# A change to a kernel

A Trainium2 kernel in Tile for eight cores. Each change is traced through the code before it is run; then its result is given, and at the end why.

## The inputs

From the reference program:

~~~python
D_MODEL = 1024
BATCH = 1
SEQ = 2048
DEPTH = 1
PLE_DIM = 256
RWKV_HEADS = 8
RWKV_HEAD_DIM = 64
RWKV_WIDTH = RWKV_HEADS * RWKV_HEAD_DIM
DECAY_LORA = 64
AAA_LORA = 64
MV_LORA = 32
GATE_LORA = 128
LNX_EPS = 64e-5
SWA_Q_HEADS = 8
SWA_KV_HEADS = 2
SWA_HEAD_DIM = 64
SWA_GROUP = SWA_Q_HEADS // SWA_KV_HEADS
SWA_WIDTH = SWA_Q_HEADS * SWA_HEAD_DIM
SWA_KV_WIDTH = SWA_KV_HEADS * SWA_HEAD_DIM
WINDOW = 128
BLOCK = 128
ATTN_SCALE = 1.0 / math.sqrt(SWA_HEAD_DIM)
REL_BUCKETS = 32
REL_MAX_DIST = 128
MIX_WIDTH = RWKV_WIDTH + SWA_WIDTH
D_FF = 4 * D_MODEL
NORM_EPS = 1e-6
RWKV_COLS = 3 * RWKV_WIDTH + DECAY_LORA + AAA_LORA + GATE_LORA
SWA_COLS = SWA_WIDTH + 2 * SWA_KV_WIDTH
IN_COLS = RWKV_COLS + SWA_COLS
kernel_name = "hymba_rwkv7_swa_sink_hybrid"
_drawn_inputs = setup_float32
def setup_float32(seed: int = 0) -> dict:
    key = jax.random.key(0)
    ks = iter(jax.random.split(key, 40))
    f32 = jnp.float32
    def nrm(shape, scale):
        return jax.random.normal(next(ks), shape, f32) * scale
    def gain(shape):
        return 1.0 + nrm(shape, 0.05)
    L, Lm1 = DEPTH, DEPTH - 1
    return {
        "x": nrm((BATCH, SEQ, D_MODEL), 1.0),
        "p": nrm((DEPTH, BATCH, SEQ, PLE_DIM), 1.0),
        "norm_mix_g": gain((L, D_MODEL)),
        "w_in": nrm((L, D_MODEL, IN_COLS), D_MODEL ** -0.5),
        "mu_shift": jax.random.uniform(next(ks), (L, RWKV_COLS), f32),
        "w0": jax.random.uniform(next(ks), (L, RWKV_WIDTH), f32, -5.0, 0.0),
        "w_up": nrm((L, DECAY_LORA, RWKV_WIDTH), 0.1),
        "a0": nrm((L, RWKV_WIDTH), 0.1),
        "a_up": nrm((L, AAA_LORA, RWKV_WIDTH), 0.5 * AAA_LORA ** -0.5),
        "g_up": nrm((L, GATE_LORA, RWKV_WIDTH), GATE_LORA ** -0.5),
        "vres_down": nrm((Lm1, D_MODEL, MV_LORA), D_MODEL ** -0.5),
        "mu_vres": jax.random.uniform(next(ks), (Lm1, MV_LORA), f32),
        "v0": 1.0 + nrm((Lm1, RWKV_WIDTH), 0.1),
        "vres_up": nrm((Lm1, MV_LORA, RWKV_WIDTH), 0.5 * MV_LORA ** -0.5),
        "k_k": 0.85 + nrm((L, RWKV_WIDTH), 0.05),
        "k_a": 1.0 + nrm((L, RWKV_WIDTH), 0.05),
        "r_k": nrm((L, RWKV_HEADS, RWKV_HEAD_DIM), 0.1),
        "lnx_g": gain((L, RWKV_WIDTH)),
        "lnx_b": nrm((L, RWKV_WIDTH), 0.01),
        "sinks": nrm((L, SWA_Q_HEADS), 1.0),
        "rel_bias": nrm((REL_BUCKETS, SWA_Q_HEADS), 0.5),
        "w_out": nrm((L, MIX_WIDTH, D_MODEL), MIX_WIDTH ** -0.5),
        "norm_mlp_g": gain((L, D_MODEL)),
        "w_ff_up": nrm((L, D_MODEL, D_FF), D_MODEL ** -0.5),
        "w_ff_down": nrm((L, D_FF, D_MODEL), D_FF ** -0.5),
        "ple_proj": nrm((L, PLE_DIM, D_MODEL), PLE_DIM ** -0.5),
        "ple_norm_g": gain((L, D_MODEL)),
        "ple_gate": nrm((L, D_MODEL, D_MODEL), D_MODEL ** -0.5),
        "final_norm_g": gain((D_MODEL,)),
    }
def setup_float32(seed=0):
    import zlib
    import numpy as np
    out = dict(_drawn_inputs(seed))
    spreads = {}
    factors = {'w_up': 3.183,
     'a0': 3.799,
     'k_k': 14.715,
     'k_a': 2.73,
     'lnx_g': 3.455,
     'lnx_b': 30.276,
     'sinks': 8.0,
     'ple_norm_g': 3.36,
     'rel_bias': 3.228}
    for name, (base, spread) in spreads.items():
        noise = np.random.default_rng([zlib.crc32(name.encode()), seed]).standard_normal(out[name].shape)
        drawn = base * np.exp(spread * noise) if base else spread * noise
        out[name] = __import__('jax').numpy.asarray(drawn.astype(out[name].dtype))
    for name, factor in factors.items():
        out[name] = (out[name] * factor).astype(out[name].dtype)
    return out
def setup_inputs():
    return {k: jnp.asarray(v).astype(jnp.bfloat16) for k, v in setup_float32(0).items()}
~~~

## The kernel

This version passes the check below. Parts that the changes do not touch are left out, as marked.

~~~python
import math
from contextlib import ExitStack
import ml_dtypes
import numpy as np
import concourse.bass as bass
from concourse import mybir
F32 = mybir.dt.float32
BF = mybir.dt.bfloat16
ACT = mybir.ActivationFunctionType
OP = mybir.AluOpType
AX = mybir.AxisListType
GROUPS = [list(range(8))]
# ... lines 13 to 16 left out
def _constants():
# ... lines 18 to 20 left out
    ident = np.eye(128)
    center = ident - same64 / 64.0
# ... lines 23 to 39 left out
    flag = np.zeros((8, 2), np.float32)
    flag[1:, 0] = 1.0
    flag[0, 1] = NEG
    return big.astype(ml_dtypes.bfloat16), hot2.astype(ml_dtypes.bfloat16), flag
def kernel(tc, ins, outs):
# ... lines 45 to 50 left out
    pid = nc.sync.partition_id()
    V, S, G, PE = nc.vector, nc.scalar, nc.gpsimd, nc.tensor
# ... lines 53 to 60 left out
    ):
        pools = {}
        def bank(name="b", dt=F32, tag=None):
            tag, bufs = pools[tag or pools["tag"]]
            return pools["pool"].tile([128, 512] if dt == F32 else [128, 1024], dt, name=name, tag=tag, bufs=bufs)
# ... lines 66 to 68 left out
        rp = rwx.enter_context(tc.sbuf_pool(name="rw", bufs=1))
        pools["pool"] = rwx.enter_context(tc.psum_pool(name="ps1", bufs=1))
        pools.update(prep=("prep", 2), sol=("sol", 4), swa=("swa", 2))
        slx = ExitStack()
# ... lines 73 to 79 stand in the diff
        mmk, ndk, adk, aok, scanm, flip = cb[:, 384:512], cb[:, 512:640], cb[:, 640:768], cb[:, 768:896], cb[:, 896:1152], cb[:, 1152:1280]
        flag = kp.tile([128, 2], F32, name="flag")
        pr = kp.tile([58, 128], BF, name="pr")
# ... lines 83 to 85 left out
        for nm, n in rows:
# ... lines 87 to 94 left out
        wtiles = [wp.tile([128, 8, 512], BF, name=f"win{i}", tag="w8k") for i in range(5)]
        order = [1536, 0, 512, 1024, 256, 768, 1280, 2304, 1792, 2048]
        wcol = {}
        win_d = ins["w_in"][0].rearrange("(k p) c -> p k c", p=128)
        def load_win(gi):
            c = order[gi]
            t = wtiles[gi // 2][:, :, (gi % 2) * 256 : (gi % 2) * 256 + 256]
# ... lines 102 to 108 stand in the diff
        snk = rp.tile([128, 8], BF, name="snk")
        pin = rp.tile([128, 2, 256], BF, name="pin")
        gple = rp.tile([128, 1024], BF, name="gple")
        gfin = kp.tile([128, 1024], BF, name="gfin")
        wple = rp.tile([128, 2, 1024], BF, name="wple")
# ... lines 114 to 120 stand in the diff
        row(S, "w0")
        nc.sync.dma_start(out=flag[:], in_=flag_d[bass.ds(pid, 1), :].to_broadcast([128, 2]))
        row(G, "a0")
        row(G, "k_k")
        row(G, "k_a")
        row(G, "r_k")
        load_win(0)
        load_win(1)
        row(nc.sync, "lnx_g")
# ... lines 130 to 137 stand in the diff
            load_win(gi)
        nc.sync.dma_start(out=hot[:], in_=hot_d[:, :])
        nc.sync.dma_start(out=rb[0:32, :], in_=ins["rel_bias"][:, :])
        nc.sync.dma_start(out=snk[:], in_=ins["sinks"][0:1, :].to_broadcast([128, 8]))
        nc.sync.dma_start(out=pin[:], in_=ins["p"][0, 0][bass.ds(pid * 256, 256), :].rearrange("(t p) f -> p t f", p=128))
        nc.sync.dma_start(out=wple[:], in_=ins["ple_proj"][0].rearrange("(k p) f -> p k f", p=128))
        nc.sync.dma_start(out=gple[:], in_=ins["ple_norm_g"][0:1, :].to_broadcast([128, 1024]))
# ... lines 145 to 152 left out
        wg_d = ins["ple_gate"][0].rearrange("(k p) f -> p k f", p=128)
        wout = [stream(wp, "w8k", wout_d, False, i, 5) for i in range(2)]
        wup = [stream(wp, "w8k", wup_d, False, i, 5) for i in range(3)]
        prm = kp.tile([128, 58], F32, name="prm")
        pb = bank("prb", BF, tag="sol")
        PE.transpose(pb[:, 0:58], pr[:], ident[0:58, 0:58])
# ... lines 159 to 167 stand in the diff
        o1 = off["mu_shift"]
        V.tensor_scalar(out=prx[:, 0:14], in0=prm[:, o1 : o1 + 14], scalar1=-1.0, scalar2=1.0, op0=OP.mult, op1=OP.add)
        o1 = off["w0"]
        V.tensor_scalar(out=prx[:, 14:22], in0=prm[:, o1 : o1 + 8], scalar1=0.5, scalar2=None, op0=OP.mult)
        o1 = off["k_a"]
        V.tensor_scalar(out=prx[:, 22:26], in0=prm[:, o1 : o1 + 4], scalar1=0.5, scalar2=None, op0=OP.mult)
        V.tensor_scalar(out=prx[:, 26:30], in0=prm[:, o1 : o1 + 4], scalar1=-0.5, scalar2=1.0, op0=OP.mult, op1=OP.add)
        rkm = rp.tile([128, 4, 128], BF, name="rkm")
        for j in range(4):
            V.tensor_scalar(out=rkm[:, j], in0=ones, scalar1=par("r_k", j), scalar2=None, op0=OP.mult)
# ... lines 178 to 192 stand in the diff
            for t in (1, 2, 0):
                V.tensor_scalar(out=dg[:, t], in0=ident, scalar1=rs[:, t : t + 1], scalar2=None, op0=OP.mult)
            hT = rp.tile([128, 8, 384], BF, name="hT")
            for k in range(8):
                b = bank("hTb", tag=("sol", "swa")[k % 2])
# ... lines 198 to 211 left out
            xwa = rp.tile([128, 256], BF, name="xwa")
            xg = rp.tile([128, 256], BF, name="xg")
            proj(12, xwa[:])
            S.activation(out=xwa[0:64, :], in_=xwa[0:64, :], func=ACT.Tanh)
            proj(13, xg[:])
            S.activation(out=xg[:], in_=xg[:], func=ACT.Tanh, scale=0.5)
# ... lines 218 to 231 stand in the diff
            Z = rp.tile([128, 5, 4, 128], BF, name="Z")
            XK = rp.tile([128, 4, 4, 128], BF, name="XK")
            zero = rp.tile([128, 512], BF, name="zero")
            V.memset(zero[:], 0.0)
            V.memset(UV[:], 0.0)
            V.memset(Z[:, 0], 0.0)
            id4 = ident.unsqueeze(1).to_broadcast([128, 4, 128])
            idr = rp.tile([128, 4, 64], BF, name="idr")
# ... lines 240 to 253 left out
            def m4(out, lhsT, rhs, start=True, stop=True):
                for c in range(4):
                    PE.matmul(out[:, c * 128 : c * 128 + 128], lhsT=lhsT[:, c], rhs=rhs[:, c], start=start, stop=stop, skip_group_check=True)
            def v4(b):
                return b[:].rearrange("p (j t) -> p j t", j=4)
            cnt = [0]
            def evict(out, in_):
                cnt[0] += 1
                if cnt[0] % 2:
# ... lines 263 to 293 stand in the diff
                G.tensor_scalar(out=th[:], in0=th[:], scalar1=1.0, scalar2=-c2, op0=OP.add, op1=OP.mult)
                V.tensor_tensor_scan(out=L[:], data0=scanm, data1=th[:], initial=0.0, op0=OP.mult, op1=OP.add)
                S.activation(out=Pc[:], in_=L[:], func=ACT.Exp)
                S.activation(out=Pi[:], in_=L[:], func=ACT.Exp, scale=-1.0)
                S.activation(out=ch(Pp[:])[:, :, 1:64], in_=ch(L[:])[:, :, 0:63], func=ACT.Exp)
                S.activation(out=Pend[:, j], in_=ch(L[:])[:, :, 63], func=ACT.Exp)
                S.activation(out=sq[:], in_=kT[:], func=ACT.Square, scale=par("k_k", j))
                bs = bank("ss_b")
                for tb in range(2):
                    PE.matmul(bs[:, tb * 2 : tb * 2 + 2], lhsT=sq[:, tb * 128 : tb * 128 + 128], rhs=ones[:, 0:128:64], start=True, stop=True, skip_group_check=True)
                rf = sp.tile([128, 4], F32, name="rnf", bufs=2)
# ... lines 305 to 314 stand in the diff
                G.tensor_mul(out=AR[:, j, :, 0, :], in0=ch(kn[:]), in1=ch(Pp[:]))
                G.tensor_mul(out=AR[:, j, :, 1, :], in0=ch(rT[:]), in1=ch(Pc[:]))
                V.tensor_scalar(out=tmp2[:], in0=taT[:], scalar1=-0.5, scalar2=-0.5, op0=OP.mult, op1=OP.add)
                V.tensor_mul(out=tmp2[:], in0=tmp2[:], in1=Pi[:])
                for h in range(2):
# ... lines 320 to 367 stand in the diff
                    for h in range(2):
                        q = half[h]
# ... lines 370 to 400 stand in the diff
                PE.matmul(b[0:8, 0:384], lhsT=rb[:], rhs=hot[:, i * 384 : i * 384 + 384], start=True, stop=True)
                V.tensor_copy(out=wv8[:, i * 384 : i * 384 + 384], in_=b[0:8, 0:384])
            G.dma_start(out=wd[:, :], in_=wv8[:])
            biasN = rp.tile([128, 8, 256], BF, name="biasN")
            biasT = rp.tile([128, 2, 8, 128], BF, name="biasT")
# ... lines 406 to 416 stand in the diff
                ms.append(front(j))
            for nm, lt, rh, add in chain_steps:
                for j in range(4):
                    m = ms[j]
                    if nm == "X0":
# ... lines 422 to 427 stand in the diff
                back(j)
            qT = rp.tile([128, 4, 256], BF, name="qT")
            for j in range(4):
                b = bank("q_b", tag="swa")
                w = wcol[1792 + j * 128]
                for k in range(8):
                    PE.matmul(b[:, 0:256], lhsT=w[:, k], rhs=hT[:, k, 128:384], start=(k == 0), stop=(k == 7))
                S.mul(out=qT[:, j], in_=b[:, 0:256], mul=0.125)
            kTT = rp.tile([128, 2, 384], BF, name="kTT")
            wk, wv = wcol[2304], wcol[2432]
            b = bank("k_b", tag="swa")
# ... lines 439 to 449 stand in the diff
            for t in range(3):
                for k in range(8):
                    PE.matmul(b[:, t * 128 : t * 128 + 128], lhsT=hT[:, k, t * 128 : t * 128 + 128], rhs=wv[:, k], start=(k == 0), stop=(k == 7))
            S.copy(out=va[:, :, :, 0:64], in_=b[:, 0:384].rearrange("p (t g d) -> p t g d", t=3, g=2))
            nmx = rp.tile([128, 2, 2, 4], BF, name="nmx")
# ... lines 455 to 471 stand in the diff
            for tb in range(2):
                V.tensor_sub(out=esk[:, tb], in0=nmx[:, tb], in1=nsk[:])
            S.activation(out=esk[:], in_=esk[:], func=ACT.Exp)
            swT = kp.tile([128, 4, 256], BF, name="swT")
# ... lines 476 to 491 stand in the diff
                    for j in range(4):
                        for kb in range(2):
                            PE.matmul(b[:, j * 66 : j * 66 + 65], lhsT=PT[:, kb, h, j * 128 : j * 128 + 128], rhs=va[:, tb + kb, j // 2, 0:65], start=(kb == 0), stop=(kb == 1))
                    b3 = b[:, 0:264].rearrange("p (j t) -> p j t", j=4)
                    den = rp.tile([128, 4], F32, name="den", bufs=2)
                    V.tensor_add(out=den[:], in0=b3[:, :, 64], in1=esk[:, tb, h])
# ... lines 498 to 512 left out
            er = kp.tile([128, 2], F32, name="er")
            for tb in range(2):
                bs = []
                for n in range(2):
                    b = bank("e_b", tag="swa")
                    for k in range(2):
                        PE.matmul(b[:], lhsT=pT[:, k, tb * 128 : tb * 128 + 128], rhs=wple[:, k, n * 512 : n * 512 + 512], start=(k == 0), stop=(k == 1))
# ... lines 520 to 547 stand in the diff
            for h in range(2):
                q = slice(h * 64, h * 64 + 64)
                b = bank("mt_b", tag="sol")
                for j in range(4):
                    PE.matmul(b[q, j * 64 : j * 64 + 64], lhsT=Z[q, 4, j, 64:128], rhs=ident[q, q], start=True, stop=True)
                evict(snd[q, :, 64:128], b[q, 0:256].rearrange("p (j t) -> p j t", j=4))
            with tc.collective(replica_groups=GROUPS, shared_outs=[allz[:]], sems=1) as cc:
# ... lines 555 to 572 stand in the diff
                for h in range(2):
                    q = slice(h * 64, h * 64 + 64)
                    b = bank("sp_b", tag="sol")
                    PE.matmul(b[q, 0:256], lhsT=ident[q, q], rhs=allz[q, r, :, 0:64], start=True, stop=r == 0, skip_group_check=True)
# ... lines 577 to 585 left out
            V.tensor_copy(out=S0[:], in_=Sp[:, bass.ds(pv, 1)].squeeze(1))
            for h in range(2):
                q = slice(h * 64, h * 64 + 64)
                for tb in range(2):
                    for j in range(4):
# ... lines 591 to 609 stand in the diff
        dbg("yT", yT[:])
# ... lines 611 to 613 left out
        with tc.sbuf_pool(name="ff", bufs=1) as fp, tc.psum_pool(name="ps2", bufs=1) as pools["pool"]:
# ... lines 615 to 703 left out
~~~

## The check

Each version is built for the chip and then run in the instruction-level simulator with its race detector on. The run must end, and the outputs must be finite and agree with the reference within bounds. A version can fail by a data race, a semaphore race, a deadlock, NaN or inf, wrong values, a read of memory that it has not written, or a refusal by the build. The simulator fills memory that was never written with NaN and refuses most reads of bytes that still belong to an earlier tile. Tile gives a tile its slot at its first write; tiles of one tag take their slots in the order in which the code first writes them, while other ready work may be reordered; a deadlock over slots is found when the kernel is built. The race detector takes semaphore waits and drains, with what follows from them, as order. Queue order serves between TensorE's matmuls and transposes, except in the row-tile case below; on another engine it does not order a compute instruction's write after an earlier compute instruction's read, whatever the distance. It also counts as data races, when nothing orders them, two engines on one PSUM bank and 32-partition quadrant, reads included; two matmuls from different row tiles of one tiling mode into one bank and quadrant; and two Pool instructions in which different Q7 cores both read or both write the same 16 partitions, the cores being counted from each operand's start partition. A wait on an engine's compute instruction covers its earlier compute instructions. Most reads of SBUF or PSUM bytes last written under another tensor's name are refused, padding included.

## Change 1, to the kernel above

~~~diff
--- before.py
+++ after.py
@@ -73,7 +73,10 @@
         sp = slx.enter_context(tc.sbuf_pool(name="solve", bufs=1))
         use("prep")
         xin = kp.tile([128, 2, 1024], BF, name="xin")
-        xh = sp.tile([128, 1024], BF, name="xh")
+        W = rp.tile([128, 2, 4, 4, 128], BF, name="W")
+        BK = rp.tile([128, 4, 4, 2, 64], BF, name="BK")
+        AR = rp.tile([128, 4, 4, 2, 64], BF, name="AR")
+        xh = W[:, 0, 0:2].rearrange("p a c t -> p (a c t)")
         xd = ins["x"][0]
         cb = kp.tile([128, 1280], BF, name="cb")
         ident, center, ones = cb[:, 0:128], cb[:, 128:256], cb[:, 256:384]
@@ -102,7 +105,8 @@
             nc.sync.dma_start(out=t, in_=win_d[:, :, c : c + 256])
             for half in range(2):
                 wcol[c + 128 * half] = t[:, :, half * 128 : half * 128 + 128]
-        lw = rp.tile([128, 512], BF, name="lw")
+        lw = rp.tile([128, 2, 512], BF, name="lw")
+        V.memset(lw[:], 0.0)
         gup = rp.tile([128, 512], BF, name="gup")
         hot = rp.tile([33, 768], BF, name="hot")
         rb = rp.tile([33, 8], BF, name="rb")
@@ -114,7 +118,7 @@
         V.memset(rb[:], NEG)
         for t in range(2):
             nc.sync.dma_start(out=xin[:, t], in_=xd[bass.ds(pid * 256 + t * 128, 128), :])
-        nc.sync.dma_start(out=xh[:], in_=xd[bass.ds((pid * 256 + 1920) % 2048, 128), :])
+        nc.sync.dma_start(out=xh, in_=xd[bass.ds((pid * 256 + 1920) % 2048, 128), :])
         S.dma_start(out=cb[:], in_=big_d[:, :])
         row(S, "norm_mix_g")
         row(S, "mu_shift")
@@ -130,8 +134,8 @@
         row(nc.sync, "lnx_b")
         row(nc.sync, "norm_mlp_g")
         load_win(2)
-        nc.sync.dma_start(out=lw[0:64, :], in_=ins["w_up"][0])
-        nc.sync.dma_start(out=lw[64:128, :], in_=ins["a_up"][0])
+        nc.sync.dma_start(out=lw[0:64, 0], in_=ins["w_up"][0])
+        nc.sync.dma_start(out=lw[64:128, 1], in_=ins["a_up"][0])
         nc.sync.dma_start(out=gup[:], in_=ins["g_up"][0])
         load_win(3)
         for gi in range(4, 10):
@@ -159,9 +163,22 @@
         V.tensor_copy(out=prm[:], in_=pb[:, 0:58])
         nhalf = kp.tile([128, 8], F32, name="nhalf")
         V.memset(nhalf[:], -0.5)
-        def rstd(out, in_, eps):
-            G.tensor_scalar(out=out, in0=in_, scalar1=eps, scalar2=None, op0=OP.add)
-            G.tensor_tensor(out=out, in0=out, in1=nhalf[:, 0 : out.shape[1]], op=OP.pow)
+        nw = kp.tile([128, 3, 16], F32, name="nw")
+        I32 = mybir.dt.int32
+        def rstd(out, in_, eps, scale=1.0):
+            n = out.free_size() if hasattr(out, "free_size") else int(np.prod(out.shape[1:]))
+            x, y, t = (nw[:, i, 0:n] for i in range(3))
+            V.tensor_scalar(out=x, in0=in_, scalar1=eps, scalar2=None, op0=OP.add)
+            V.tensor_scalar(out=y.bitcast(I32), in0=x.bitcast(I32), scalar1=1, scalar2=None, op0=OP.logical_shift_right)
+            V.tensor_scalar(out=y.bitcast(I32), in0=y.bitcast(I32), scalar1=-1.0, scalar2=float(0x5F3759DF), op0=OP.mult, op1=OP.add)
+            for it in range(3):
+                V.scalar_tensor_tensor(out=t, in0=y, scalar=-0.5, in1=y, op0=OP.mult, op1=OP.mult)
+                V.tensor_mul(out=t, in0=t, in1=x)
+                if it == 2 and scale != 1.0:
+                    V.tensor_scalar(out=t, in0=t, scalar1=1.5, scalar2=scale, op0=OP.add, op1=OP.mult)
+                    V.tensor_mul(out=out, in0=t, in1=y)
+                else:
+                    V.scalar_tensor_tensor(out=out if it == 2 else y, in0=t, scalar=1.5, in1=y, op0=OP.add, op1=OP.mult)
         def par(nm, i):
             return prm[:, off[nm] + i : off[nm] + i + 1]
         prx = kp.tile([128, 40], F32, name="prx")
@@ -178,15 +195,15 @@
         if True:
             ss = kp.tile([128, 3], F32, name="ss")
             rs = kp.tile([128, 3], F32, name="rs")
-            junk = sp.tile([128, 1024], BF, name="junk")
+            junk = BK[:, 0:2].rearrange("p a c b t -> p (a c b t)")
             dg = sp.tile([128, 3, 128], BF, name="dg")
-            xs = [xh[:], xin[:, 0], xin[:, 1]]
+            xs = [xh, xin[:, 0], xin[:, 1]]
             for t in (1, 2, 0):
                 if t == 2:
-                    jv = sp.tile([128, 1024], BF, name="jv")
-                    V.scalar_tensor_tensor(out=jv[:], in0=xs[t], scalar=1.0 / 1024.0, in1=xs[t], op0=OP.mult, op1=OP.mult, accum_out=ss[:, t : t + 1])
+                    jv = AR[:, 0:2].rearrange("p a c b t -> p (a c b t)")
+                    V.scalar_tensor_tensor(out=jv, in0=xs[t], scalar=1.0 / 1024.0, in1=xs[t], op0=OP.mult, op1=OP.mult, accum_out=ss[:, t : t + 1])
                 else:
-                    S.activation(out=junk[:], in_=xs[t], func=ACT.Square, scale=1.0 / 32.0, accum_out=ss[:, t : t + 1])
+                    S.activation(out=junk, in_=xs[t], func=ACT.Square, scale=1.0 / 32.0, accum_out=ss[:, t : t + 1])
             rstd(rs[:, 1:3], ss[:, 1:3], 1e-6)
             rstd(rs[:, 0:1], ss[:, 0:1], 1e-6)
             V.tensor_mul(out=rs[:, 0:1], in0=rs[:, 0:1], in1=flag[:, 0:1])
@@ -218,14 +235,11 @@
             V.tensor_scalar(out=xg[:], in0=xg[:], scalar1=0.5, scalar2=0.5, op0=OP.mult, op1=OP.add)
             vT = rp.tile([128, 4, 256], BF, name="vT")
             Pend = rp.tile([128, 4, 4], F32, name="Pend")
-            BK = rp.tile([128, 4, 4, 2, 64], BF, name="BK")
-            AR = rp.tile([128, 4, 4, 2, 64], BF, name="AR")
             E = rp.tile([128, 4, 256], BF, name="E")
             Fb = rp.tile([128, 4, 256], BF, name="Fb")
             GT = rp.tile([128, 4, 4, 64], BF, name="GT")
             BKT = rp.tile([128, 4, 4, 128], BF, name="BKT")
             UV = rp.tile([128, 2, 4, 4, 64], BF, name="UV")
-            W = rp.tile([128, 2, 4, 4, 128], BF, name="W")
             Rf = rp.tile([128, 4, 4, 64], BF, name="Rf")
             idp = rp.tile([128, 4, 4, 64], BF, name="idp")
             Rg = rp.tile([128, 4, 256], BF, name="Rg")
@@ -263,31 +277,52 @@
                     V.tensor_copy(out=out, in_=in_)
                 else:
                     S.copy(out=out, in_=in_)
-            tags = dict(AD="t1", N4="t1", D4="t1", D1="t2", A4="t2", ET="t2", N2="t3", D3="t3", X0="t3", A2="t4", A8="t4", X1="t4", D2="t5", X2="t5", AO="t6", X3="t6")
+            tags = dict(AD="t1", A4="t1", ET="t1", N2="t3", X0="t3", X3="t3", A2="t4", X1="t4", AO="t6", X2="t6")
+            D4t = [sp.tile([128, 4, 128], BF, name=f"D4{c}") for c in range(4)]
+            for c in range(4):
+                G.memset(D4t[c][:], 0.0)
             def sol(name):
                 return sp.tile([128, 4, 128], BF, name=name, tag=tags[name], bufs=4)
             def step(name, lhsT, rhs, add=None, out=None):
                 b = bank(name + "_b", tag="sol")
+                m4(b, lhsT, rhs)
+                t = sol(name)[:] if out is None else out
                 if add is not None:
-                    PE.matmul(b[:], lhsT=ident, rhs=add[:].rearrange("p j t -> p (j t)"), start=True, stop=False, skip_group_check=True)
-                m4(b, lhsT, rhs, start=add is None, stop=True)
-                t = sol(name)[:] if out is None else out
-                evict(t, v4(b))
+                    V.tensor_add(out=t, in0=v4(b), in1=add)
+                else:
+                    S.copy(out=t, in_=v4(b))
+                return t
+            def cstep(name, lhsT, rhs, add=None, block=None):
+                b = bank(name + "_b", tag="sol")
+                for c in range(4):
+                    PE.matmul(b[:, c * 64 : c * 64 + 64], lhsT=lhsT[:, c], rhs=rhs[:, c], start=True, stop=True, skip_group_check=True)
+                b4 = b[:, 0:256].rearrange("p (j t) -> p j t", j=4)
+                if block is not None:
+                    for h in range(2):
+                        q = half[h]
+                        V.tensor_add(out=block[q, :, q], in0=b4[q], in1=add[q])
+                    return block[:]
+                t = sp.tile([128, 4, 64], BF, name=name, tag="c" + name, bufs=4)[:]
+                if add is not None:
+                    V.tensor_add(out=t, in0=b4, in1=add)
+                else:
+                    S.copy(out=t, in_=b4)
                 return t
             half = [slice(0, 64), slice(64, 128)]
             def prep(j):
                 def tt(name, dt=BF):
                     return sp.tile([128, 256], dt, name=name, bufs=2)
-                rT, kT, taT, Pc, Pi, sq, kn, k2, tmp, tmp2 = (tt(n) for n in ("rT", "kT", "taT", "Pc", "Pi", "sq", "kn", "k2", "tmp", "tmp2"))
+                rT, kT, taT, Pc, Pi, kn, k2, tmp, tmp2 = (tt(n) for n in ("rT", "kT", "taT", "Pc", "Pi", "kn", "k2", "tmp", "tmp2"))
+                sq, rk, bv = k2, tmp, tmp2
                 th, L = tt("th", F32), tt("L", F32)
                 Pp = PPt[j % 2]
                 proj(j, rT[:])
                 proj(4 + j, kT[:])
                 proj(8 + j, vT[:, j])
                 bw = bank("lw_b")
-                PE.matmul(bw[:, 0:256], lhsT=lw[0:64, j * 128 : j * 128 + 128], rhs=xwa[0:64, :], start=True, stop=True)
+                PE.matmul(bw[:, 0:256], lhsT=lw[:, 0, j * 128 : j * 128 + 128], rhs=xwa[:], start=True, stop=True)
                 ba = bank("la_b")
-                PE.matmul(ba[:, 0:256], lhsT=lw[64:128, j * 128 : j * 128 + 128], rhs=xwa[64:128, :], start=True, stop=True)
+                PE.matmul(ba[:, 0:256], lhsT=lw[:, 1, j * 128 : j * 128 + 128], rhs=xwa[:], start=True, stop=True)
                 S.activation(out=th[:], in_=bw[:, 0:256], func=ACT.Tanh, scale=0.5, bias=prx[:, 14 + j : 15 + j])
                 S.activation(out=taT[:], in_=ba[:, 0:256], func=ACT.Tanh, scale=0.5, bias=prx[:, 18 + j : 19 + j])
                 c2 = 0.5 * math.exp(-0.5)
@@ -305,10 +340,11 @@
                 rnb = sp.tile([128, 4], BF, name="rnb", bufs=2)
                 V.tensor_scalar(out=rf[:], in0=bs[:, 0:4], scalar1=1e-24, scalar2=None, op0=OP.max)
                 G.tensor_tensor(out=rnb[:], in0=rf[:], in1=nhalf[:, 0:4], op=OP.pow)
+                rn2 = sp.tile([128, 4, 64], BF, name="rn2", bufs=2)
+                G.tensor_copy(out=rn2[:], in_=rnb[:].unsqueeze(2).to_broadcast([128, 4, 64]))
                 bn = bank("rn_b")
                 for tb in range(2):
-                    for h in range(2):
-                        PE.matmul(bn[half[h], tb * 128 : tb * 128 + 128], lhsT=rnb[:, tb * 2 + h : tb * 2 + h + 1].to_broadcast([128, 64]), rhs=ident, start=True, stop=True, skip_group_check=True)
+                    PE.matmul(bn[:, tb * 128 : tb * 128 + 128], lhsT=rn2[:, tb * 2 : tb * 2 + 2].rearrange("p a t -> p (a t)"), rhs=ident, start=True, stop=True, skip_group_check=True)
                 V.scalar_tensor_tensor(out=kn[:], in0=kT[:], scalar=par("k_k", j), in1=bn[:, 0:256], op0=OP.mult, op1=OP.mult)
                 V.tensor_scalar(out=tmp[:], in0=taT[:], scalar1=prx[:, 22 + j : 23 + j], scalar2=prx[:, 26 + j : 27 + j], op0=OP.mult, op1=OP.add)
                 V.tensor_mul(out=k2[:], in0=kT[:], in1=tmp[:])
@@ -320,48 +356,51 @@
                     q = half[h]
                     V.tensor_mul(out=BK[q, j, :, h, :], in0=ch(kn[q]), in1=ch(tmp2[q]))
                     V.tensor_mul(out=BK[q, j, :, 1 - h, :], in0=ch(k2[q]), in1=ch(Pi[q]))
-                rk = tt("rk")
                 G.tensor_mul(out=rk[:], in0=rT[:], in1=k2[:])
                 bb = bank("bo_b")
                 PE.matmul(bb[:, 0:256], lhsT=rkm[:, j], rhs=rk[:], start=True, stop=True)
                 bg = bank("g_b")
                 PE.matmul(bg[:, 0:256], lhsT=gup[:, j * 128 : j * 128 + 128], rhs=xg[:], start=True, stop=True)
-                bv = tt("bv")
                 V.tensor_mul(out=bv[:], in0=bb[:, 0:256], in1=vT[:, j])
                 S.mul(out=E[:, j], in_=bg[:, 0:256], mul=par("lnx_g", j))
                 V.scalar_tensor_tensor(out=Fb[:, j], in0=bv[:], scalar=par("lnx_b", j), in1=bg[:, 0:256], op0=OP.add, op1=OP.mult)
             def front(j):
                 ND, AB = NDt[j], ABt[j]
-                for h in range(2):
-                    q = half[h]
-                    b = bank("mm_b", tag="sol")
-                    for c in range(4):
-                        PE.matmul(b[:, c * 128 : c * 128 + 128], lhsT=BK[q, j, c].rearrange("p a t -> p (a t)"), rhs=AR[q, j, c].rearrange("p a t -> p (a t)"), start=True, stop=True)
-                    V.tensor_mul(out=W[:, h, j], in0=v4(b), in1=mmk.unsqueeze(1).to_broadcast([128, 4, 128]))
-                    G.tensor_mul(out=ND[q, :, q], in0=W[q, h, j, :, 0:64], in1=ndk[q, q].unsqueeze(1).to_broadcast([64, 4, 64]))
-                    b = bank("a_b", tag="sol")
-                    for c in range(4):
-                        PE.matmul(b[q, c * 64 : c * 64 + 64], lhsT=AR[q, j, c, 0, :], rhs=BK[q, j, c, h, :], start=True, stop=True)
-                    S.copy(out=AB[q, :, q], in_=b[q, 0:256].rearrange("p (j t) -> p j t", j=4))
+                bm = [bank("mm_b", tag="sol") for h in range(2)]
+                for c in range(4):
+                    for h in range(2):
+                        q = half[h]
+                        PE.matmul(bm[h][:, c * 128 : c * 128 + 128], lhsT=BK[q, j, c].rearrange("p a t -> p (a t)"), rhs=AR[q, j, c].rearrange("p a t -> p (a t)"), start=True, stop=True)
                 bkp = sp.tile([128, 4, 128], BF, name="bkp", bufs=2)
                 G.tensor_mul(out=bkp[:], in0=BK[:, j].rearrange("p c a t -> p c (a t)"), in1=Pend[:, j].unsqueeze(2).to_broadcast([128, 4, 128]))
                 G.tensor_mul(out=idp[:, j], in0=idr[:], in1=Pend[:, j].unsqueeze(2).to_broadcast([128, 4, 64]))
+                ba = [bank("a_b", tag="sol") for h in range(2)]
+                for c in range(4):
+                    for h in range(2):
+                        q = half[h]
+                        PE.matmul(ba[h][q, c * 64 : c * 64 + 64], lhsT=AR[q, j, c, 0, :], rhs=BK[q, j, c, h, :], start=True, stop=True)
+                D1 = sp.tile([128, 4, 64], BF, name="D1", bufs=4)
+                for h in range(2):
+                    q = half[h]
+                    V.tensor_mul(out=W[:, h, j], in0=v4(bm[h]), in1=mmk.unsqueeze(1).to_broadcast([128, 4, 128]))
+                    G.tensor_mul(out=ND[q, :, q], in0=W[q, h, j, :, 0:64], in1=ndk[q, q].unsqueeze(1).to_broadcast([64, 4, 64]))
+                    G.tensor_add(out=D1[q], in0=ND[q, :, q], in1=idr[q])
+                    S.copy(out=AB[q, :, q], in_=ba[h][q, 0:256].rearrange("p (j t) -> p j t", j=4))
+                bv = bank("v_b", tag="sol")
+                for c in range(4):
+                    for h in range(2):
+                        PE.matmul(bv[half[1 - h], c * 64 : c * 64 + 64], lhsT=vT[:, j, c * 64 : c * 64 + 64], rhs=center[:, half[h]], start=True, stop=True, skip_group_check=True)
+                for h in range(2):
+                    q = half[1 - h]
+                    S.copy(out=UV[q, h, j], in_=bv[q, 0:256].rearrange("p (j t) -> p j t", j=4))
                 bt = bank("bkt_b", BF, tag="sol")
                 for c in range(4):
                     PE.transpose(bt[:, c * 128 : c * 128 + 128], bkp[:, c], ident)
                 S.copy(out=BKT[:, j], in_=bt[:, 0:512].rearrange("p (j t) -> p j t", j=4))
-                bv = bank("v_b", tag="sol")
-                for c in range(4):
-                    for h in range(2):
-                        PE.matmul(bv[half[1 - h], c * 64 : c * 64 + 64], lhsT=vT[:, j, c * 64 : c * 64 + 64], rhs=center[:, half[h]], start=True, stop=True, skip_group_check=True)
-                for h in range(2):
-                    q = half[1 - h]
-                    S.copy(out=UV[q, h, j], in_=bv[q, 0:256].rearrange("p (j t) -> p j t", j=4))
-                AD, AO, D1 = sol("AD")[:], sol("AO")[:], sol("D1")[:]
+                AD, AO = sol("AD")[:], sol("AO")[:]
                 V.tensor_mul(out=AD, in0=AB[:], in1=adk.unsqueeze(1).to_broadcast([128, 4, 128]))
                 V.tensor_mul(out=AO, in0=AB[:], in1=aok.unsqueeze(1).to_broadcast([128, 4, 128]))
-                G.tensor_add(out=D1, in0=ND[:], in1=id4)
-                return dict(ND=ND[:], AD=AD, AO=AO, D1=D1)
+                return dict(ND=ND[:], AD=AD, AO=AO, D1=D1[:])
             def x0(j, m):
                 bx = bank("x0_b", tag="sol")
                 for c in range(4):
@@ -370,31 +409,37 @@
                         PE.matmul(bx[q, c * 128 : c * 128 + 64], lhsT=AR[:, j, c, 0, :], rhs=ident[:, q], start=True, stop=True, skip_group_check=True)
                         PE.matmul(bx[q, c * 128 + 64 : c * 128 + 128], lhsT=W[:, h, j, c, 0:64], rhs=UV[:, h, j, c, :], start=True, stop=True, skip_group_check=True)
                 m["X0"] = sol("X0")[:]
-                evict(m["X0"], v4(bx))
+                S.copy(out=m["X0"], in_=v4(bx))
             chain_steps = [
-                ("N2", "AD", "ND", None), ("A2", "ND", "AD", None), ("D2", "A2", "D1", "D1"), ("N4", "A2", "N2", None),
-                ("A4", "N2", "A2", None), ("D3", "A4", "D2", "D2"), ("A8", "N4", "A4", None), ("D4", "A8", "D3", "D3"),
-                ("ET", "AO", "D4", None), ("X0", None, None, None), ("X1", "D4", "X0", None), ("X2", "ET", "X1", "X1"),
+                ("N2", "AD", "ND", None), ("A2", "ND", "AD", None), ("A4", "N2", "A2", None), ("D2", "A2", "D1", "D1"),
+                ("D3", "A4", "D2", "D2"), ("Yd", "A4", "D3", None), ("X0", None, None, None), ("D4", "A4", "Yd", "D3"),
+                ("ET", "AO", "D4", None), ("X1", "D4", "X0", None), ("X2", "ET", "X1", "X1"),
                 ("X3", "ET", "X2", "X1"), ("X4", "ET", "X3", "X1"),
             ]
             def back(j):
                 for h in range(2):
                     q = half[h]
                     G.tensor_copy(out=UV[q, h, j], in_=XK[q, j, :, 64:128])
+                bg = [bank("gt_b", tag="sol") for h in range(2)]
+                br = [bank("rf_b", tag="prep") for h in range(2)]
                 for h in range(2):
                     q = half[h]
-                    bg = bank("gt_b", tag="sol")
-                    PE.matmul(bg[q, 0:256], lhsT=ident[q, q], rhs=idp[q, j].rearrange("p j t -> p (j t)"), start=True, stop=False, skip_group_check=True)
-                    for c in range(4):
-                        PE.matmul(bg[q, c * 64 : c * 64 + 64], lhsT=XK[q, j, c, 0:64], rhs=BKT[q, j, c, q], start=False, stop=True, skip_group_check=True)
-                    evict(GT[q, j], bg[q, 0:256].rearrange("p (j t) -> p j t", j=4))
+                    PE.matmul(bg[h][q, 0:256], lhsT=ident[q, q], rhs=idp[q, j].rearrange("p j t -> p (j t)"), start=True, stop=False, skip_group_check=True)
+                for c in range(4):
+                    for h in range(2):
+                        q = half[h]
+                        PE.matmul(bg[h][q, c * 64 : c * 64 + 64], lhsT=XK[q, j, c, 0:64], rhs=BKT[q, j, c, q], start=False, stop=True, skip_group_check=True)
                 for h in range(2):
                     q = half[h]
-                    br = bank("rf_b", tag="prep")
-                    PE.matmul(br[q, 0:256], lhsT=ident[q, q], rhs=AR[q, j, :, 1, :], start=True, stop=False, skip_group_check=True)
-                    for c in range(4):
-                        PE.matmul(br[q, c * 64 : c * 64 + 64], lhsT=XK[q, j, c, 0:64], rhs=W[q, h, j, c, 64:128], start=False, stop=True, skip_group_check=True)
-                    evict(Rf[q, j], br[q, 0:256].rearrange("p (j t) -> p j t", j=4))
+                    PE.matmul(br[h][q, 0:256], lhsT=ident[q, q], rhs=AR[q, j, :, 1, :], start=True, stop=False, skip_group_check=True)
+                for c in range(4):
+                    for h in range(2):
+                        q = half[h]
+                        PE.matmul(br[h][q, c * 64 : c * 64 + 64], lhsT=XK[q, j, c, 0:64], rhs=W[q, h, j, c, 64:128], start=False, stop=True, skip_group_check=True)
+                for h in range(2):
+                    q = half[h]
+                    evict(GT[q, j], bg[h][q, 0:256].rearrange("p (j t) -> p j t", j=4))
+                    evict(Rf[q, j], br[h][q, 0:256].rearrange("p (j t) -> p j t", j=4))
             wv8 = rp.tile([8, 768], BF, name="wv8")
             for i in range(2):
                 b = bank("rel_b", tag="swa")
@@ -406,11 +451,8 @@
             G.dma_start(out=biasN[:], in_=bass.AP(wd, 384, [[1, 128], [768, 8], [1, 256]]))
             for kb in range(2):
                 G.dma_start(out=biasT[:, kb], in_=bass.AP(wd, 129 - 128 * kb, [[1, 128], [768, 8], [1, 128]]))
-            frow = rp.tile([1, 256], BF, name="frow")
-            V.memset(frow[:], 0.0)
-            V.tensor_copy(out=frow[:, 0:128], in_=flag[0:1, 1:2].to_broadcast([1, 128]))
-            onerow = rp.tile([1, 128], BF, name="onerow")
-            V.memset(onerow[:], 1.0)
+            biasP = rp.tile([128, 8, 128], BF, name="biasP")
+            V.tensor_scalar(out=biasP[:], in0=biasN[:, :, 0:128], scalar1=flag[:, 1:2], scalar2=None, op0=OP.add)
             ms = []
             for j in range(4):
                 prep(j)
@@ -422,6 +464,8 @@
                         x0(j, m)
                     elif nm == "X4":
                         step(nm, m[lt], m[rh], add=m[add], out=XK[:, j])
+                    elif nm in ("D2", "D3", "Yd", "D4"):
+                        m[nm] = cstep(nm, m[lt], m[rh], add=m[add] if add else None, block=D4t[j] if nm == "D4" else None)
                     else:
                         m[nm] = step(nm, m[lt], m[rh], add=m[add] if add else None)
             for j in range(4):
@@ -439,11 +483,8 @@
             for k in range(8):
                 PE.matmul(b[:, 0:384], lhsT=wk[:, k], rhs=hT[:, k], start=(k == 0), stop=(k == 7))
             S.copy(out=kTT[:, 0], in_=b[:, 0:384])
-            b = bank("k_b", tag="swa")
             for h in range(2):
-                for k in range(8):
-                    PE.matmul(b[h * 64 : h * 64 + 64, 0:384], lhsT=wk[:, k, (1 - h) * 64 : (1 - h) * 64 + 64], rhs=hT[:, k], start=(k == 0), stop=(k == 7))
-            S.copy(out=kTT[:, 1], in_=b[:, 0:384])
+                G.dma_start(out=kTT[half[h], 1], in_=kTT[half[1 - h], 0])
             va = rp.tile([128, 3, 2, 66], BF, name="va")
             V.memset(va[:], 1.0)
             b = bank("v_b2", tag="swa")
@@ -455,17 +496,23 @@
             nsk = rp.tile([128, 2, 4], BF, name="nsk")
             V.tensor_scalar(out=nsk[:], in0=snk[:].rearrange("p (j h) -> p h j", h=2), scalar1=-1.0, scalar2=None, op0=OP.mult)
             for tb in range(2):
-                for h in range(2):
-                    q = slice(h * 64, h * 64 + 64)
-                    for jj in range(2):
-                        b = bank("lg_b", tag="swa")
-                        PE.matmul(b[:], lhsT=flip, rhs=biasN[:, h + 4 * jj : h + 4 * jj + 3 : 2, :], start=True, stop=False, skip_group_check=True)
+                for jj in range(2):
+                    bs = [bank("lg_b", tag="swa") for h in range(2)]
+                    for h in range(2):
+                        hs = slice(h + 4 * jj, h + 4 * jj + 3, 2)
+                        b3 = bs[h][:].rearrange("p (j t) -> p j t", j=2)
                         if tb == 0:
-                            PE.matmul(b[:], lhsT=onerow[:], rhs=frow[:].unsqueeze(1).to_broadcast([1, 2, 256]), start=False, stop=False, skip_group_check=True)
-                        for i in range(2):
+                            PE.matmul(b3[:, :, 0:128], lhsT=flip, rhs=biasP[:, hs, :], start=True, stop=False, skip_group_check=True)
+                            PE.matmul(b3[:, :, 128:256], lhsT=flip, rhs=biasN[:, hs, 128:256], start=False, stop=False, skip_group_check=True)
+                        else:
+                            PE.matmul(bs[h][:], lhsT=flip, rhs=biasN[:, hs, :], start=True, stop=False, skip_group_check=True)
+                    for i in range(2):
+                        for h in range(2):
+                            q = half[h]
                             j = jj * 2 + i
-                            PE.matmul(b[:, i * 256 : i * 256 + 256], lhsT=qT[q, j, tb * 128 : tb * 128 + 128], rhs=kTT[q, (j // 2) ^ h, tb * 128 : tb * 128 + 256], start=False, stop=True, skip_group_check=True)
-                        V.tensor_reduce(out=nmx[:, tb, h, jj * 2 : jj * 2 + 2], in_=b[:].rearrange("p (j t) -> p j t", j=2), axis=AX.X, op=OP.max, negate=True)
+                            PE.matmul(bs[h][:, i * 256 : i * 256 + 256], lhsT=qT[q, j, tb * 128 : tb * 128 + 128], rhs=kTT[q, (j // 2) ^ h, tb * 128 : tb * 128 + 256], start=False, stop=True, skip_group_check=True)
+                    for h in range(2):
+                        V.tensor_reduce(out=nmx[:, tb, h, jj * 2 : jj * 2 + 2], in_=bs[h][:].rearrange("p (j t) -> p j t", j=2), axis=AX.X, op=OP.max, negate=True)
             for tb in range(2):
                 V.tensor_tensor(out=nmx[:, tb], in0=nmx[:, tb], in1=nsk[:], op=OP.min)
             esk = rp.tile([128, 2, 2, 4], F32, name="esk")
@@ -476,16 +523,18 @@
             for tb in range(2):
                 PT = rp.tile([128, 2, 2, 512], BF, name="PT", bufs=1)
                 for kb in range(2):
-                    for h in range(2):
-                        q = slice(h * 64, h * 64 + 64)
-                        b = bank("lt_b", tag="swa")
-                        PE.matmul(b[:], lhsT=flip, rhs=biasT[:, kb, h:8:2, :], start=True, stop=False, skip_group_check=True)
+                    bs = [bank("lt_b", tag="swa") for h in range(2)]
+                    t0 = (tb + kb) * 128
+                    for h in range(2):
+                        PE.matmul(bs[h][:], lhsT=flip, rhs=biasT[:, kb, h:8:2, :], start=True, stop=False, skip_group_check=True)
                         for j in range(4):
-                            t0 = (tb + kb) * 128
-                            PE.matmul(b[:, j * 128 : j * 128 + 128], lhsT=kTT[q, (j // 2) ^ h, t0 : t0 + 128], rhs=qT[q, j, tb * 128 : tb * 128 + 128], start=False, stop=False, skip_group_check=True)
-                        for j in range(4):
-                            PE.matmul(b[:, j * 128 : j * 128 + 128], lhsT=nmx[:, tb, h, j : j + 1].to_broadcast([128, 128]), rhs=ident, start=False, stop=True, skip_group_check=True)
-                        S.activation(out=PT[:, kb, h], in_=b[:], func=ACT.Exp, bias=flag[:, 1:2] if (tb == 0 and kb == 0) else 0.0)
+                            PE.matmul(bs[h][:, j * 128 : j * 128 + 128], lhsT=nmx[:, tb, h, j : j + 1].to_broadcast([128, 128]), rhs=ident, start=False, stop=False, skip_group_check=True)
+                    for j in range(4):
+                        for h in range(2):
+                            q = half[h]
+                            PE.matmul(bs[h][:, j * 128 : j * 128 + 128], lhsT=kTT[q, (j // 2) ^ h, t0 : t0 + 128], rhs=qT[q, j, tb * 128 : tb * 128 + 128], start=False, stop=True, skip_group_check=True)
+                    for h in range(2):
+                        S.activation(out=PT[:, kb, h], in_=bs[h][:], func=ACT.Exp, bias=flag[:, 1:2] if (tb == 0 and kb == 0) else 0.0)
                 so = rp.tile([128, 4, 2, 64], BF, name="so", bufs=1)
                 for h in range(2):
                     b = bank("pv_b", tag="swa")
@@ -520,28 +569,33 @@
                     S.activation(out=jple[:], in_=b[:], func=ACT.Square, scale=1.0 / 32.0, accum_out=es[:, tb, n : n + 1])
                     bs.append(b)
                 V.tensor_add(out=er[:, tb : tb + 1], in0=es[:, tb, 0:1], in1=es[:, tb, 1:2])
-                rstd(er[:, tb : tb + 1], er[:, tb : tb + 1], 1e-6)
-                V.tensor_scalar(out=er[:, tb : tb + 1], in0=er[:, tb : tb + 1], scalar1=0.5, scalar2=None, op0=OP.mult)
+                rstd(er[:, tb : tb + 1], er[:, tb : tb + 1], 1e-6, scale=0.5)
                 for n in range(2):
                     V.scalar_tensor_tensor(out=ep[:, tb, n * 512 : n * 512 + 512], in0=bs[n][:], scalar=er[:, tb : tb + 1], in1=gple[:, n * 512 : n * 512 + 512], op0=OP.mult, op1=OP.mult)
             slx.close()
             xp = rwx.enter_context(tc.sbuf_pool(name="xch", bufs=1))
-            Y = [bank("yE", tag="prep"), bank("yO", tag="prep")]
-            for h in range(2):
-                PE.matmul(Y[h][:], lhsT=zero[:, 0:128], rhs=zero[:], start=True, stop=False, skip_group_check=True)
+            LZ = xp.tile([128, 4, 4, 64], BF, name="LZ")
+            for c2 in range(2):
+                b = bank("lz_b", tag="sol")
+                for i in range(2):
+                    for j in range(4):
+                        for h in range(2):
+                            q = half[h]
+                            col = i * 256 + j * 64
+                            PE.matmul(b[q, col : col + 64], lhsT=BKT[:, j, c2 * 2 + i, q], rhs=UV[:, h, j, c2 * 2 + i, :], start=True, stop=True, skip_group_check=True)
+                evict(LZ[:, c2 * 2 : c2 * 2 + 2], b[:].rearrange("p (c j t) -> p c j t", c=2, j=4))
             for c in range(4):
-                t0 = (c % 2) * 64
+                bz = [bank("z_b", tag="sol") for h in range(2)]
+                for j in range(4):
+                    for h in range(2):
+                        q = half[h]
+                        PE.matmul(bz[h][q, j * 128 : j * 128 + 128], lhsT=GT[q, j, c, :], rhs=Z[q, c, j, :], start=(j == 0), stop=False, skip_group_check=True)
                 for h in range(2):
                     q = half[h]
-                    bz = bank("z_b", tag="sol")
-                    for j in range(4):
-                        PE.matmul(bz[q, j * 128 : j * 128 + 128], lhsT=GT[q, j, c, :], rhs=Z[q, c, j, :], start=(j == 0), stop=False, skip_group_check=True)
-                    for j in range(4):
-                        PE.matmul(bz[q, j * 128 : j * 128 + 64], lhsT=BKT[:, j, c, q], rhs=UV[:, h, j, c, :], start=False, stop=(j == 3), skip_group_check=True)
-                    if h:
-                        S.copy(out=Z[q, c + 1], in_=bz[q, :].rearrange("p (j t) -> p j t", j=4))
-                    else:
-                        V.tensor_copy(out=Z[q, c + 1], in_=bz[q, :].rearrange("p (j t) -> p j t", j=4))
+                    z4 = bz[h][q, :].rearrange("p (j t) -> p j t", j=4)
+                    PE.matmul(z4[:, :, 0:64], lhsT=ident[q, q], rhs=LZ[q, c], start=False, stop=True, skip_group_check=True)
+                S.copy(out=Z[half[1], c + 1], in_=bz[1][half[1], :].rearrange("p (j t) -> p j t", j=4))
+                V.tensor_copy(out=Z[half[0], c + 1], in_=bz[0][half[0], :].rearrange("p (j t) -> p j t", j=4))
             snd = xp.tile([128, 4, 128], BF, name="snd")
             allz = xp.tile([128, 8, 4, 128], BF, name="allz")
             V.tensor_copy(out=snd[:, :, 0:64], in_=Z[:, 4, :, 0:64])
@@ -555,18 +609,31 @@
                 (recv,) = cc.sems
                 inc = cc.remote_dma_broadcast_einops(allz[:].rearrange("p r j t -> p r (j t)"), snd[:].rearrange("p j t -> p (j t)"), remote_sem=recv, repeat="R p f -> S p R f")
                 cc.wait_inc(recv, inc, acquire=[allz[:]])
+            Y = [bank("yE", tag="prep"), bank("yO", tag="prep")]
+            for h in range(2):
+                PE.matmul(Y[h][:], lhsT=zero[:, 0:128], rhs=zero[:], start=True, stop=False, skip_group_check=True)
             for c in range(4):
                 t0 = (c % 2) * 64
                 for h in range(2):
-                    q = half[h]
-                    bq = bank("rg_b", tag="sol")
                     for j in range(4):
                         col = (c // 2) * 256 + j * 64
                         PE.matmul(Y[h][t0 : t0 + 64, col : col + 64], lhsT=W[:, h, j, c, 64:128], rhs=UV[:, h, j, c, :], start=False, stop=False, skip_group_check=True)
-                        if c:
-                            PE.matmul(Y[h][t0 : t0 + 64, col : col + 64], lhsT=Rf[q, j, c, :], rhs=Z[q, c, j, 0:64], start=False, stop=False, skip_group_check=True)
-                        PE.matmul(bq[q, j * 64 : j * 64 + 64], lhsT=Z[q, c, j, 64:128], rhs=Rf[q, j, c, :], start=True, stop=True)
-                    evict(Rg[q, :, c * 64 : c * 64 + 64], bq[q, 0:256].rearrange("p (j t) -> p j t", j=4))
+            for c in range(1, 4):
+                t0 = (c % 2) * 64
+                for j in range(4):
+                    for h in range(2):
+                        q = half[h]
+                        col = (c // 2) * 256 + j * 64
+                        PE.matmul(Y[h][t0 : t0 + 64, col : col + 64], lhsT=Rf[q, j, c, :], rhs=Z[q, c, j, 0:64], start=False, stop=False, skip_group_check=True)
+            for c in range(4):
+                bq = [bank("rg_b", tag="sol") for h in range(2)]
+                for j in range(4):
+                    for h in range(2):
+                        q = half[h]
+                        PE.matmul(bq[h][q, j * 64 : j * 64 + 64], lhsT=Z[q, c, j, 64:128], rhs=Rf[q, j, c, :], start=True, stop=True)
+                for h in range(2):
+                    q = half[h]
+                    evict(Rg[q, :, c * 64 : c * 64 + 64], bq[h][q, 0:256].rearrange("p (j t) -> p j t", j=4))
             Sp = xp.tile([128, 8, 4, 64], BF, name="Sp")
             V.memset(Sp[:, 0], 0.0)
             for r in range(7):
@@ -591,19 +658,21 @@
                         col = tb * 256 + j * 64
                         PE.matmul(Y[h][:, col : col + 64], lhsT=Rg[q, j, tb * 128 : tb * 128 + 128], rhs=S0[q, j, :], start=False, stop=True, skip_group_check=True)
             yT = kp.tile([128, 4, 256], BF, name="yT")
+            sqy = xp.tile([128, 2, 8, 64], F32, name="sqy")
+            vs = xp.tile([128, 2, 2, 4], F32, name="vs")
+            for h in range(2):
+                S.activation(out=sqy[:, h], in_=Y[h][:].rearrange("p (j t) -> p j t", j=8), func=ACT.Square, scale=0.125)
+                V.tensor_reduce(out=vs[:, h].rearrange("p a j -> p (a j)"), in_=sqy[:, h], axis=AX.X, op=OP.add)
+            vsf = vs[:].rearrange("p h a j -> p (h a j)")
+            rstd(vsf, vsf, 64e-5)
+            yh = xp.tile([128, 2, 4, 2, 64], BF, name="yh")
             for tb in range(2):
-                yh = rp.tile([128, 4, 2, 64], BF, name="yh", bufs=1)
                 for h in range(2):
                     y3 = Y[h][:, tb * 256 : tb * 256 + 256].rearrange("p (j t) -> p j t", j=4)
-                    sqy = rp.tile([128, 4, 64], F32, name="sqy", bufs=1)
-                    S.activation(out=sqy[:], in_=y3, func=ACT.Square, scale=0.125)
-                    vs = rp.tile([128, 4], F32, name="vs", bufs=2)
-                    V.tensor_reduce(out=vs[:], in_=sqy[:], axis=AX.X, op=OP.add)
-                    rstd(vs[:], vs[:], 64e-5)
-                    V.tensor_mul(out=yh[:, :, h, :], in0=y3, in1=vs[:].unsqueeze(2).to_broadcast([128, 4, 64]))
+                    V.tensor_mul(out=yh[:, tb, :, h, :], in0=y3, in1=vs[:, h, tb].unsqueeze(2).to_broadcast([128, 4, 64]))
                 b = bank("yt_b", BF, tag="sol")
                 for j in range(4):
-                    PE.transpose(b[:, j * 128 : j * 128 + 128], yh[:, j].rearrange("p h d -> p (h d)"), ident)
+                    PE.transpose(b[:, j * 128 : j * 128 + 128], yh[:, tb, j].rearrange("p h d -> p (h d)"), ident)
                 tsl = slice(tb * 128, tb * 128 + 128)
                 V.tensor_mul(out=yT[:, :, tsl], in0=b[:, 0:512].rearrange("p (j t) -> p j t", j=4), in1=E[:, :, tsl])
                 V.tensor_add(out=yT[:, :, tsl], in0=yT[:, :, tsl], in1=Fb[:, :, tsl])
~~~

### Trace

1. The diff, in order:
- `xh`, `junk`, `jv` become views of `W`, `BK`, `AR`, which are now created early in `rp`.
- `lw` becomes [128, 2, 512], zeroed, with two half-filled planes.
- `rstd` moves from a Pool power to a Vector bit trick through `nw`.
- `tags` shrinks to t1, t3, t4, t6. `D4t`, `cstep` and c-tags appear, and `step` adds on Vector.
- `prep` aliases `sq`, `rk`, `bv` to `k2`, `tmp`, `tmp2`. `rn2` replaces the 64-column broadcast matmuls.
- `front`, the chain and `back` interleave the two halves over paired banks.
- `biasP` replaces `frow`/`onerow`. `kTT[:, 1]` comes by DMA.
- `lg_b` and `lt_b` are paired and reordered.
- `LZ` is precomputed, `Y` is opened after the collective, and the final norm is batched over 16 columns.

2. Views. `W[:, 0, 0:2]` is 2·4·128 = 1024 contiguous elements, and `BK[:, 0:2]` and `AR[:, 0:2]` are 2·4·2·64 = 1024. Could `front` overwrite `xh` too soon, or read leftovers? The uses share a tensor, so access history orders them. `W[:, h, j]` is written whole for each (h, j) before it is read. `BK[q, j, :, h]` and `BK[q, j, :, 1 - h]` cover both a-indices in both halves, and `AR[:, j, :, 0/1]` covers both planes. Closed.

3. `lw`. `V.memset(lw[:], 0.0)` precedes the DMAs into `lw[0:64, 0]` and `lw[64:128, 1]`. With K = 128, plane 0 multiplies rows 64–127 of `xwa` by zero. `proj(12, xwa[:])` writes all those rows, so zero meets finite data and the product is unchanged.

4. `rstd`. The shift on int32 is bitwise. The next instruction computes 1597463007 − y in fp32, exact only to about 64 units. Does that spoil the seed? For x = 1, y is near 1064786399, and an error of 64 in 2^23 is far below the seed's own 3%. Three steps of y(1.5 − 0.5xy²) follow. With `scale=0.5` the last step gives (t + 1.5)·0.5·y. Widths are 2, 1 and 16, and `nw` holds 16. The in-place `vsf` call reads its input only in the first instruction.

5. Slots, tag by tag, four buffers each.
- t1: AD0..3, A4 0..3, ET0..3. A4[0] needs AD[0] free; its last readers are N2[0] and A2[0], earlier in the list. ET needs A4 free; `Yd` and `D4` read it last, before ET.
- t3: N2, X0, X3. N2 ends at A4 and X0 ends at X1.
- t4: A2 ends at D2, before X1.
- t6: AO ends at ET, before X2.
No slot waits on a later reader.

6. Algebra. D3 gains N4·D2; Yd = N4·D3; D4 = D3 + N4·Yd = (I + N8)·D3, as A8 gave before. A compact [128, 4, 64] right side under a block-diagonal lhsT keeps the halves stacked. `D1[q] = ND[q, :, q] + idr[q]` is that form of ND + identity. ET and X1 need the full block, supplied by `block[q, :, q]` over `G.memset(D4t[c][:], 0.0)`. Each Vector add has one PSUM input, and its operands start at the same partition.

7. Banks in `front`. The `sol` tag has four: mm0, mm1, a0, a1, and then `v_b` reuses one of theirs. Their readers, `V.tensor_mul(out=W...)` and `S.copy(out=AB...)`, precede it in the code. Row tile h writes only `bm[h]` and `ba[h]`, so no two row tiles share a bank. In `back`, `bg[h]` and `br[h]` split the same way, and two `prep` buffers hold `br`.

8. Pool cores. `G.tensor_add(out=D1[q], ...)` at q = 64 has core 0 on partitions 64–79, while `G.tensor_mul(out=idp...)` reads `idr` from start 0, with core 4 there. Do different cores reading `idr` conflict? The passing order already puts `ND[q]` at start 64 beside the full `bkp` with no data link, so different starts on shared partitions did not alone trip the check. The `D1` reads of `idr` are new, however. Tile supplies the semaphores; nothing printed shows how it treats this pair. It stays as a risk, not a finding.

9. `prep` aliases. `sq` is read by the `ss_b` matmuls before `k2` is written. `tmp` is last read making `k2`, before `rk`. `tmp2` is last read filling `BK`, before `bv`. For `rn2`, out[m, n] = rnb[n, tb·2 + m//64], the old value.

10. Attention. For tb = 0, the `biasP` matmul with start clears the whole bank's bits, which the Trainium skill's PSUM page gives as the zero region. The `biasN` half then overwrites at clear bits, and the query-key matmuls accumulate at set ones. `biasP` adds `flag[:, 1:2]`, NEG on core 0 and 0 elsewhere, to the first 128 keys, as `frow` did. `kTT[half[h], 1]` receives the other half of plane 0, equal to the swapped projection. The `lt_b` reorder keeps the flip matmul first.

11. State. `LZ` for c2 = 0 fills columns 0–511 on both halves, one start matmul per region, so a cleared bit loses no sum. In bank `bz[h]`, GT writes j = 0 with start, then j = 1..3 overwrite, setting all bits; the ident·LZ matmul adds into columns 0–63 of each 128. `Y[h]` takes K = 128 matmuls and row tile h only. The `prep` banks are free after `back`.

12. Norm. `sqy[:, h]` groups 8 blocks of 64 as tb·4 + j, matching `vs[:, h, tb]`. Each `yh[:, tb]` slice is filled by both h before its transpose.

13. Space. In `solve`, the three views free 6 KiB and t2/t5 free 8; D4, c-tags, D1 and `rn2` add 13 and the aliases return 3. `xch` grows about 8 KiB after `solve` closes. No overflow is indicated.

14. Forecast: nothing certain was found. The riskiest new accesses are the `idr` reads of step 8, and the early views on `W`, closed by the single-tensor ordering of step 2. A pass is expected, with a data race as the residual.

Verdict before the run: it passes the check (chance of passing: 75 in 100).

### Result

The version passed the check.

## Why change 1 passed

A near version deadlocked:

~~~text
concourse.bass_interp.DeadlockException: Deadlock detected!
Tile wst_2219 (needed by I-2220, InstDMACopy from kernel.py::152) is waiting for a slot of tag 'w8k' of pool 'wA' (bufs=5); all of that tag's slots are held by wst_169, wst_171, wst_173, wst_175, wst_177.
Tile rf_b_1382 (needed by I-1394, InstMatmult from kernel.py::434) is waiting for a slot of tag 'prep' of pool 'ps1' (bufs=2); all of that tag's slots are held by rf_b_1352, rf_b_1353.
Tile X0_1125 (needed by I-1126, InstTensorCopy from kernel.py::412) is waiting for a slot of tag 't1' of pool 'solve' (bufs=4); all of that tag's slots are held by A4_1001, A4_1008, A4_1015, A4_1022.
[cut]
~~~

From that version to this one:

~~~diff
--- before.py
+++ after.py
@@ -278,5 +278,5 @@
                 else:
                     S.copy(out=out, in_=in_)
-            tags = dict(AD="t1", A4="t1", X0="t1", N2="t3", ET="t3", A2="t4", X1="t4", AO="t6", X2="t6", X3="t5")
+            tags = dict(AD="t1", A4="t1", ET="t1", N2="t3", X0="t3", X3="t3", A2="t4", X1="t4", AO="t6", X2="t6")
             D4t = [sp.tile([128, 4, 128], BF, name=f"D4{c}") for c in range(4)]
             for c in range(4):
~~~

The place most easily broken is slot reuse in the solve chain, where each `sol` tag has `bufs=4` and each step is run for all four `j` before the next. The line that keeps it right is the `tags` dict, with `ET="t1"` and `X0="t3"`.

In `chain_steps`, X0 stands before `("D4", "A4", "Yd", "D3")`, which is the last reader of A4. The near version had `X0="t1"`, so X0 needed slots that A4 held until D4 had run. The message says this: X0_1125 waits on tag 't1', held by four A4 tiles.

D4 could not run first, likely because of PSUM. `x0` takes one `sol` bank per `j`, four in all by `sol=("sol", 4)`. Those banks wait for the X0 copy, and D4's bank comes after them in the same tag. The message is cut, and the part printed does not show the PSUM side. Its `rf_b` and `wst` waits are likely downstream.

Here X0 follows N2, whose last reader is the A4 step, earlier in the list. ET follows A4, whose last reader D4 precedes ET. X3 follows X0, last read by X1. X1 follows A2, last read by D2, and X2 follows AO, last read by ET. The deciding rule, first writes in code order, is the stated Tile behaviour, and the message agrees.

On a chip. No chip run of this version is shown, and a pass in the simulator leaves that open.

The trace in hindsight. One clause of step 1 is false: the diff does not interleave the chain's halves over paired banks, since `step`, `cstep` and `x0` each take one `sol` bank per `j`; of the three parts that the clause names, only `front` and `back` pair banks. Nothing later rests on that clause. Step 5 decided it: it compares the last reader of each old tile with the first write of the next in t1, t3, t4 and t6, including `Yd` and `D4` reading A4 before ET. The near version fails this same comparison, because there X0 takes A4's slots and is written before `D4` reads A4. It does not count the PSUM banks that close the cycle. The sums in step 13 recount correctly: 6 and 8 KiB freed, 13 added, 3 returned.

Step 8 left the Pool reads of `idr` open. The result settles that doubt for this checker only; its reasoning from the earlier `bkp` order was an inference. Step 3 rests on the body of `proj`, and step 6 on the contents of `idr`, both in left-out lines.

To carry over. When a change reorders chain steps and reassigns shared tile tags, check for each tag that the old tile's last reader precedes the next tile's first write in code order, and count the PSUM banks held in between.
